# A change to a kernel

A Trainium2 kernel in raw Bass. Each change is traced through the code before it is run; then its result is given, and at the end why.

## The inputs

From the reference program:

~~~python
D_MODEL = 2048
BATCH = 1
SEQ = 256
DEPTH = 2
N_MIXERS = 2
N_RET_LAYERS = (DEPTH + 1) // 2
N_MLA_LAYERS = DEPTH // 2
EPS = 1e-6
ROPE_BASE = 10000.0
BLOCK = 128
RET_HEADS = 8
RET_DK = D_MODEL // RET_HEADS
RET_DV = 2 * RET_DK
RET_WIDTH = RET_HEADS * RET_DV
RET_QK = RET_HEADS * RET_DK
RET_IN = 2 * RET_QK + 2 * RET_WIDTH
MLA_HEADS = 16
MLA_NOPE = 128
MLA_ROPE = 64
MLA_V = 128
MLA_Q_RANK = 512
MLA_KV_RANK = 512
MLA_WIDTH = MLA_HEADS * MLA_V
MLA_IN = MLA_Q_RANK + MLA_KV_RANK + MLA_ROPE + MLA_WIDTH
DEPTH_2 = 1
HEAD_DIM = 64
N_FOX_HEADS = 16
N_DIL_HEADS = 16
FOX_WIDTH = N_FOX_HEADS * HEAD_DIM
DIL_WIDTH = N_DIL_HEADS * HEAD_DIM
MIX_WIDTH = FOX_WIDTH + DIL_WIDTH
ROPE_THETA = 500000.0
ROPE_DIM = HEAD_DIM // 4
DILATED_PAIRS = ((128, 1), (512, 4), (2048, 16))
Q_BLOCK = 128
PEER_HEADS = 8
PEER_N_KEYS = 128
PEER_N_EXPERTS = PEER_N_KEYS * PEER_N_KEYS
PEER_KEY_DIM = 256
PEER_HALF = PEER_KEY_DIM // 2
PEER_TOPK = 16
PEER_TOKEN_BLOCK = 128
def setup_inputs(seed=0):
    out = dict(first_inputs(seed))
    for name, value in second_inputs(seed + 1).items():
        if name != "x":
            out[name + "_2"] = value
    return out
def setup_inputs(seed=0):
    import zlib
    import numpy as np
    out = dict(_drawn_inputs(seed))
    spreads = {}
    factors = {'ada_b': 3.973,
     'ret_gn_g': 4.089,
     'mla_q_norm_g': 8.0,
     'mla_kv_norm_g': 7.938,
     'fox_out_gain_2': 19.013,
     'dil_out_gain_2': 18.431,
     'ffn_norm_gain_2': 34.31,
     'final_norm_gain_2': 7.443}
    for name, (base, spread) in spreads.items():
        noise = np.random.default_rng([zlib.crc32(name.encode()), seed]).standard_normal(out[name].shape)
        drawn = base * np.exp(spread * noise) if base else spread * noise
        out[name] = jnp.asarray(drawn.astype(out[name].dtype))
    for name, factor in factors.items():
        out[name] = (out[name] * factor).astype(out[name].dtype)
    return out
~~~

## The kernel

This version passes the check below. Parts that the changes do not touch are left out, as marked.

~~~python
from contextlib import ExitStack
import numpy as np
import concourse.bass as bass
from concourse import mybir
from concourse.alu_op_type import AluOpType as ALU
F = mybir.dt.float32
FR = mybir.dt.float32r
I32 = mybir.dt.int32
U32 = mybir.dt.uint32
ACT = mybir.ActivationFunctionType
AX = mybir.AxisListType
D = 2048
# ... lines 13 to 25 left out
K_ID, K_ONE, K_PM, K_PD, K_TRI = 0, 128, 256, 384, 512
# ... lines 27 to 79 left out
    def at(self, key):
        return self.sem, self.step * self.place[key]
    def to(self, key):
        self.made += 1
        assert self.place[key] == self.made, (key, self.made)
        return self.sem, self.step
# ... lines 86 to 88 left out
    def to(self):
        self.n += 1
        return self.sem, 1
    def at(self):
        return self.sem, self.n
def flat(x):
    return x.rearrange("p a b -> p (a b)")
def build(nc, A, out):
    ctx = ExitStack()
    with ctx:
        def sem(name):
            return ctx.enter_context(nc.semaphore(name))
        def sig(name, keys, step=1):
            return Sig(sem(name), keys, step)
# ... lines 103 to 112 left out
        ps = ctx.enter_context(nc.psum_tensor("ps", [128, 8, 512], F))
        bank = [ps[:, i, :] for i in range(8)]
        def at(off, *shape, of=arena):
            n = int(np.prod(shape))
            (lo_, _), seg = next((k, v) for k, v in of.items() if k[0] <= off and off + n <= k[1])
            a = seg[:, off - lo_:off - lo_ + n]
            if len(shape) == 2:
                a = a.rearrange("p (a b) -> p a b", a=shape[0])
            if len(shape) == 3:
                a = a.rearrange("p (a b c) -> p a b c", a=shape[0], b=shape[1])
            return a
        KB = 256
        X = at(0, 2, D)
        HT = (at(16 * KB, 16, 256, of=arena_r), at(32 * KB, 16, 256, of=arena_r))
        RAWS = 48 * KB
        HLS = 80 * KB
        YG = 112 * KB
        GBA = at(144 * KB, D)
        GBB = at(152 * KB, D)
        W = 160 * KB
        small = [192 * KB]
# ... lines 134 to 138 left out
        IDN = cst[:, K_ID:K_ID + 128]
        ONES = cst[:, K_ONE:K_ONE + 128]
# ... lines 141 to 170 left out
        YS = (at(16 * KB, 32, 256, of=arena_r), at(W, 32, 256, of=arena_r))
# ... lines 172 to 187 left out
        RAW = at(144 * KB, 512)
        RT = [at(144 * KB + 512 + 512 * i, 512) for i in range(2)]
        OS = (at(16 * KB, 16, 256, of=arena_r), at(32 * KB, 16, 256, of=arena_r))
# ... lines 191 to 194 left out
        RAW2 = [at(152 * KB, 512), at(144 * KB + 1408, 512)]
        RT2 = [at(152 * KB + 512 + 512 * i, 512) for i in range(2)]
        LF, LA, LM = (at(YG + 6144 + 256 * i, 256) for i in range(3))
        LT = at(152 * KB + 1536, 2, 128)
        NOT16 = st[:, 14:15]
        CN, CONE = at(144 * KB + 896, 256), at(144 * KB + 1152, 256)
# ... lines 201 to 205 left out
        XNT, HNG = at(144 * KB, 8, 256), at(144 * KB + 1792, 2, G1C)
# ... lines 207 to 213 left out
        scratch, kept, kept2 = column(W), column(192 * KB + K_DM), column(192 * KB + K_PM)
        CA, EQ = scratch(4, 256)[0], scratch(64, 16)[0]
        VAL, IDX, IDF = scratch(16, 16)[0], scratch(16, 16)[0], scratch(16, 16)[0]
        TV, TC = scratch(8, 16)[0], scratch(128)[0]
        WK = scratch(256)[0]
        II = [scratch(128)[0] for _ in range(2)]
        IF, scratch_end = zip(*[scratch(128) for _ in range(2)])
# ... lines 221 to 227 stand in the diff
        STEPN = kept(130)[0]
        STEP, NEG, POS = STEPN[:, 0:128], STEPN[:, 128:129], STEPN[:, 129:130]
        LESS = kept(128, of=arena_r)[0]
        IDR, kept_end = kept(128, of=arena_r)
# ... lines 232 to 234 left out
        ubuf = [at(W + G2C * i, G2C) for i in range(4)] + [HNG[:, i, 0:G2C] for i in range(2)] + [at(144 * KB, G2C)]
        sbuf = [[at(W + 8192 - n * (i + 1), n) for i in range(NS)] for n in (D1, D2)]
        big = nc.alloc_sbuf_tensor_at("big", [128, 32768], F, offset=base + 16 * 1024)[:, 0:32768]
        DH = big.rearrange("p (i t) -> p i t", t=256)
        I1_ORDER = [*range(64), *range(96, 128), *range(64, 96)]
        PH = [at(144 * KB + 512 * i, 4, 128) for i in range(2)]
# ... lines 241 to 246 stand in the diff
        def row_slot(n):
            r = max(i for i, (first, _) in enumerate(RINGS) if n >= first)
            return r, (n - RINGS[r][0]) % RINGS[r][1]
        def row_buf(n):
# ... lines 251 to 264 left out
        def addw(fns, n=1024):
            for fn in fns:
                plan.append(("w", n, fn, None))
                if ticks and sum(p[0] == "w" for p in plan) % 9 in (1, 3, 5, 7, 8):
# ... lines 269 to 370 left out
        before = {}
# ... lines 372 to 462 left out
        gate_in, gate_exp, gate_made = sig("gate_in", range(2)), sig("gate_exp", range(2)), sig("gate_made", range(2))
        rows_used = sig("rows_used", range(512))
        pairs64 = range(64)
# ... lines 466 to 479 stand in the diff
        built, stored = sig("built", fours), sig("stored", fours)
        block_used = sig("block_used", range(255))
        dense_made = sig("dense_made", range(4))
        gain_made = sig("gain_made", [0])
# ... lines 484 to 490 stand in the diff
            return bank[BANK_OF[x, p]]
        def raw_of(w):
            i = entry_of[w]
# ... lines 494 to 498 left out
        def bc2(a):
            return a.unsqueeze(1).broadcast_to([128, 2, 256])
        halves2 = ((0, 128), (128, 384))
        def mla_units(i):
            each = (0,) * 12 + (3, 3, 3, 3, 2, 2)
            return range(sum(each[:i]), sum(each[:i + 1]))
        def fox_units(i):
            each = (0,) * 9 + (1, 2, 1, 2, 1, 2, 1, 2, 1, 1, 1, 1)
# ... lines 507 to 513 stand in the diff
            def small_tensors():
                sp.dma_start(cst[:, K_ONE:K_DM], A["table"][:, K_ONE:K_DM]).then_inc(*d_cst.to("all"))
                r0 = 16
                for x, (name, n) in enumerate((("norm_g", 32), ("attn_norm_gain_2", 16), ("ffn_norm_gain_2", 16),
# ... lines 518 to 538 left out
            for b in range(256):
# ... lines 540 to 547 left out
                if b == 130:
                    sp.wait_ge(*picked.at((1, 31)))
# ... lines 550 to 559 left out
        def gpsimd(g):
# ... lines 561 to 564 left out
            g.dma_start(flat(DTAB), A["decay"]).then_inc(*d_dec.to("all"))
# ... lines 566 to 587 left out
        def scalar(s):
            steps = Chain(sem("act_steps"))
            def cast(w):
# ... lines 591 to 595 left out
                s.copy(hi_of(w), raw_of(w)).then_inc(*hi_made.to(w))
            def turn(x, p, scale, bias, dst):
                T = TC_[p % 2] if x == "C" else flat(XNT[:, 2 * p:2 * p + 2, :]) if x == "E" and p < 4 else TT[p % 2]
                if p % 2:
# ... lines 600 to 602 left out
                    for j in range(2):
                        k = 2 * p + j
                        o, i_, sc = T[:, j * 256:(j + 1) * 256], bank_of_pair(x, p)[:, j * 256:(j + 1) * 256], scale[:, k:k + 1]
                        if bias is None:
                            r = s.activation(o, i_, ACT.Copy, scale=sc)
                        else:
                            r = s.activation(o, i_, ACT.Identity, scale=sc, bias=bias[:, k:k + 1])
# ... lines 610 to 613 left out
                s.copy(flat(dst[0][:, 2 * p:2 * p + 2, :]), T).then_inc(*turn_hi.to((x, p)))
            def norm(x, col):
                s.activation(st[:, col:col + 2], st[:, col:col + 2], ACT.Sqrt, bias=epsc).then_inc(*root.to(x))
# ... lines 617 to 636 left out
            def gate_copy(y, g):
                s.wait_ge(*gate_sum.at((y, g)))
                s.copy((GBA, GBB)[y][:, g * 512:(g + 1) * 512], bank[7]).then_inc(*gate_row.to((y, g)))
# ... lines 640 to 645 left out
            def flip_copy(x, i):
# ... lines 647 to 649 left out
                s.copy(PTB[i % 2], bank[6][:, 0:384]).then_inc(*flip_copied.to((x, i)))
# ... lines 651 to 669 left out
            def v_copy(h):
# ... lines 671 to 673 left out
                for t in range(2):
                    s.wait_ge(*(used_up if t else first_bank).at(w))
                    s.copy(VV[:, t, :], bank[2 + t]).then_inc(*v_copied.to((h, t)))
            def g_act(h):
# ... lines 678 to 680 left out
                for p in range(2):
                    s.wait_ge(*(used_up if p else first_bank).at(w))
                    s.activation(flat(SG[:, 2 * p:2 * p + 2, :]), bank[4 + p], ACT.Silu).then_inc(*g_silu.to((h, p)))
            def ret_roots(h):
                for t in range(2):
                    s.wait_ge(*ret_var.at((h, t)))
                    s.activation(st[:, 8 + t:9 + t], mv[:, t, 1:2], ACT.Sqrt, bias=epsc).then_inc(*ret_root.to((h, t)))
# ... lines 688 to 705 left out
            def ret_slab(i):
# ... lines 707 to 709 left out
                s.copy(flat(YS[0])[:, sl], flat(YT)[:, sl]).then_inc(*slab_hi.to(("Y", i)))
# ... lines 711 to 727 left out
            for part in range(2):
# ... lines 729 to 733 left out
                for t in range(2):
# ... lines 735 to 739 left out
                    s.activation(st[:, c:c + 1], st[:, c:c + 1], ACT.Sqrt, bias=epsc).then_inc(*lat_root.to((part, t)))
# ... lines 741 to 756 left out
            s.copy(RAW[:, 0:256], bank[2][:, 0:256]).then_inc(*rot_copied.to("KR"))
            for g in range(1, 4):
                silu_gate(g)
            def lat_group(g):
# ... lines 761 to 763 left out
                for p in range(2):
                    s.wait_ge(*(used_up if p else first_bank).at(w0 + 1))
                    s.copy(flat(QN[a][:, 2 * p:2 * p + 2, :]), bank[p]).then_inc(*qn_copied.to((g, p)))
# ... lines 767 to 771 left out
                s.copy(RAW, bank[2]).then_inc(*rot_copied.to(("M", g)))
# ... lines 773 to 778 left out
                for t in range(2):
                    s.wait_ge(*(used_up if t else first_bank).at(w0 + 7))
                    s.copy(VM[a][:, t, :], bank[2 + t]).then_inc(*vm_copied.to((g, t)))
# ... lines 782 to 784 left out
            def slab(i):
                s.wait_ge(*att_out.at(("M", 4 * i + 3)))
                sl = slice(1024 * i, 1024 * i + 1024)
                s.copy(flat(OS[0])[:, sl], flat(SGM)[:, sl]).then_inc(*slab_hi.to(("S", i)))
# ... lines 789 to 814 left out
            for g in range(6):
# ... lines 816 to 828 left out
                if g == 1:
# ... lines 830 to 832 left out
                    s.activation(LA[0:16, :], LA[0:16, :], ACT.Ln, bias=1.0).then_inc(*forget_a.to("ln"))
            def dil_groups():
                k = 0
                for j, g in enumerate(DIL_ORDER):
# ... lines 837 to 842 left out
                    for p in range(2):
                        s.wait_ge(*(used_up if p else first_bank).at(w0 + 7))
                        if g < 4:
                            if k >= 2:
                                s.wait_ge(*rotated.at(("D", k - 2)))
                            s.copy(RAW2[k % 2], bank[b0 + p]).then_inc(*rot_copied.to(("D", k)))
                            k += 1
                        else:
                            s.copy(DV[:, p, (g - 4) * 512:(g - 3) * 512], bank[b0 + p]).then_inc(*dv_copied.to((g - 4, p)))
                    yield
            def mix_part(part):
                for t in range(2):
# ... lines 855 to 859 left out
                    s.activation(st[:, c:c + 1], st[:, c:c + 1], ACT.Sqrt, bias=epsc).then_inc(*mix_root.to((t, part)))
# ... lines 861 to 903 left out
            def sel_copy(t, g):
                s.wait_ge(*sel_scored.at((t, g)))
                s.wait_ge(*hn_made.at(1))
                s.copy(SC[t][:, g * 512:(g + 1) * 512], bank[4 + g]).then_inc(*sel_copied.to((t, g)))
            s.wait_ge(*turn_lo.at(("E", 7)))
            for g in range(4):
# ... lines 910 to 914 left out
                for p in range(2):
                    s.wait_ge(*(used_up if p else first_bank).at(PQW + 8 * g + 7))
                    c = 4 * g + 2 * p
                    s.copy(flat(QT[:, c:c + 2, :]), bank[2 * (g % 2) + p]).then_inc(*query_copied.to((g, p)))
# ... lines 919 to 924 left out
            s.copy(IDR, IDN).then_inc(*rounded.to(0))
            def picks(t):
                s.wait_ge(*gate_in.at(t))
                s.activation(GT[t], GT[t], ACT.Exp).then_inc(*gate_exp.to(t))
                s.copy(flat(EFR[t]), flat(EF[t])).then_inc(*picks_rounded.to(t))
                s.wait_ge(*picks_turned.at(t))
                s.mul(SECOND[t], bank[t][:, 0:128], -1.0).then_inc(*turned_read.to(t))
            for q in pairs64:
# ... lines 933 to 940 left out
                s.copy(flat(DH[:, i1:i1 + 2, :]), bank[4 + q % 4]).then_inc(*hid_stored.to(q))
            def pick_hot_(t, q):
                o = flat(PH[q % 2])
# ... lines 944 to 950 stand in the diff
                s.wait_ge(*rows_picked.at((t, q)))
# ... lines 952 to 960 stand in the diff
                    *stored.to((t, q)))
            def gelu(t):
                s.wait_ge(*hid_all.at(t))
                s.activation(HD[t], HD[t], ACT.Gelu_apprx_tanh).then_inc(*gelud.to(t))
            def coefficients(t):
                s.wait_ge(*coef_turned.at(t))
                s.copy(CFT[t], bank[5 * t][:, 0:128]).then_inc(*coef_copied.to(t))
            def first_tile(q):
                o2 = OH2[0]
                if q < 32:
                    if q:
                        s.wait_ge(*built.at((0, q - 1)))
                    for k in range(4):
                        c = 4 * q + k
                        r = s.activation(o2[:, k, :], STEP, ACT.Abs, bias=SECOND[0][:, c:c + 1])
                    r.then_inc(*less_read.to((0, q)))
                    s.wait_ge(*less_read.at((0, q)))
                    s.activation(flat(o2), flat(o2), ACT.Relu, scale=-1.0, bias=1.0).then_inc(*second_hot.to((0, q)))
                if q:
                    store(0, q - 1)
            def second_tile(q):
                o2 = flat(OH2[q % 2])
                if q < 32:
                    s.wait_ge(*compared.at((1, q)))
                    s.wait_ge(*built.at(fours[max(31, 30 + q)]))
                    s.activation(o2, bank[2 + q % 2], ACT.Abs).then_inc(*less_read.to((1, q)))
                    s.wait_ge(*less_read.at((1, q)))
                    s.activation(o2, o2, ACT.Relu, scale=-1.0, bias=1.0).then_inc(*second_hot.to((1, q)))
# ... lines 989 to 993 left out
                    rows_copy(0, q - 1)
            for q in range(33):
                if q < 32:
# ... lines 997 to 1014 stand in the diff
                second_tile(q)
            s.wait_ge(*dense_made.at(3))
            for t in range(2):
# ... lines 1018 to 1029 left out
            for t in range(2):
                s.wait_ge(*last_sum.at(t))
                s.activation(st[:, 30 + t:31 + t], st[:, 30 + t:31 + t], ACT.Sqrt, bias=epsc).then_inc(*last_root.to(t))
        def vector(v):
# ... lines 1034 to 1047 left out
            def first_products(i, q, k):
# ... lines 1049 to 1055 left out
                else:
                    last = max(j for j in range(k) if j not in TENSOR_K)
                    v.wait_ge(*ada_v.at(entry_of_mod[q, last]))
                    r = v.scalar_tensor_tensor(out=acc, in0=w, scalar=c, in1=acc, op0=ALU.mult, op1=ALU.add)
                r.then_inc(*ada_v.to(i))
            def first_modulation(q):
                m, c = (x[:, 0:32].rearrange("p (s n) -> p s n", s=2)[:, :, 4 * q:4 * q + 4] for x in (mod, colB))
                v.wait_ge(*summed.at(("first", q)))
                v.tensor_tensor(m, bank[6 + q % 2][:, 0:8].rearrange("p (s n) -> p s n", s=2), c,
                                ALU.add).then_inc(*modded.to(("first", q)))
            def ada(i, layer, g, u):
# ... lines 1067 to 1072 left out
                for k in (2 * u, 2 * u + 1):
# ... lines 1074 to 1076 left out
                    else:
                        r = v.scalar_tensor_tensor(out=acc[h], in0=w, scalar=cact[:, k:k + 1], in1=acc[h],
                                                   op0=ALU.mult, op1=ALU.add)
                r.then_inc(*ada_v.to(i))
            def modulation(layer, g):
                c = layer * 48 + g * 4
                v.wait_ge(*summed.at((layer, g)))
                v.tensor_tensor(mod[:, c:c + 4], bank[7][:, 0:4], colB[:, c:c + 4], ALU.add).then_inc(*modded.to((layer, g)))
# ... lines 1085 to 1089 left out
            def turn(x, p, scale, bias, dst):
                T = TC_[p % 2] if x == "C" else flat(XNT[:, 2 * p:2 * p + 2, :]) if x == "E" and p < 4 else TT[p % 2]
                if p % 2 == 0:
# ... lines 1093 to 1095 left out
                    for j in range(2):
                        k = 2 * p + j
                        o, i_, sc = T[:, j * 256:(j + 1) * 256], bank_of_pair(x, p)[:, j * 256:(j + 1) * 256], scale[:, k:k + 1]
                        if bias is None:
                            r = v.tensor_scalar(o, i_, sc, None, ALU.mult)
                        else:
                            r = v.tensor_scalar(o, i_, sc, bias[:, k:k + 1], ALU.mult, ALU.add)
                    r.then_inc(*turn_v.to((x, p)))
                v.wait_ge(*turn_hi.at((x, p)))
                h, l = (flat(d[:, 2 * p:2 * p + 2, :]) for d in dst)
# ... lines 1106 to 1113 left out
            def mean_square(x, col, last):
                v.wait_ge(*last)
                v.tensor_reduce(st[:, col:col + 2], SQ, AX.X, ALU.add).then_inc(*mean_sq.to(x))
# ... lines 1117 to 1125 left out
            def project_out(x, w0, units, gate, done=0):
                for n in range(4):
# ... lines 1128 to 1130 left out
                    for t in range(2):
# ... lines 1132 to 1141 left out
                        v.tensor_tensor(xs, o, xs, ALU.add).then_inc(*out_added.to((x, n, t)))
# ... lines 1143 to 1150 left out
            def rotate(key, b, m, dst, co, si, raw, rt, sc):
# ... lines 1152 to 1163 left out
                if sc is None:
                    v.tensor_tensor(dst, rt[0][:, 0:n], rt[1][:, 0:n], ALU.add).then_inc(*rotated.to(key))
                else:
                    v.tensor_tensor(rt[0][:, 0:n], rt[0][:, 0:n], rt[1][:, 0:n], ALU.add).then_inc(*steps.to())
# ... lines 1168 to 1184 left out
            def trig():
# ... lines 1186 to 1189 left out
                for j in range(2):
# ... lines 1191 to 1193 left out
                    for sh in (0.25, 0.0):
                        v.wait_ge(*steps.at())
                        v.tensor_scalar(KK, AN, TWO_PI_INV, sh, ALU.mult, ALU.add).then_inc(*steps.to())
                        yield
                        v.wait_ge(*steps.at())
                        v.tensor_scalar(KK, KK, MAGIC, None, ALU.add).then_inc(*steps.to())
# ... lines 1200 to 1203 left out
                        for c, other in ((C1, AN), (C2, RR), (C3, RR)):
                            v.wait_ge(*steps.at())
                            v.scalar_tensor_tensor(out=RR, in0=KK, scalar=-c, in1=other, op0=ALU.mult,
                                                   op1=ALU.add).then_inc(*steps.to())
                            yield
                        if sh:
                            v.wait_ge(*steps.at())
                            v.tensor_scalar(RR, RR, 1.5707963267948966, None, ALU.add).then_inc(*steps.to())
# ... lines 1212 to 1225 left out
            for q in range(4):
# ... lines 1227 to 1230 left out
                v.scalar_tensor_tensor(out=gs[:, c], in0=mod[:, 16 + 4 * q:20 + 4 * q], scalar=1.0,
                                       in1=colA[:, 16 + 4 * q:20 + 4 * q], op0=ALU.add, op1=ALU.mult).then_inc(*gains.to(("N0", q)))
# ... lines 1233 to 1243 left out
            def qk_rotate(h):
                w = 13 if h == 0 else 24 * h + 7
                for part in range(2):
# ... lines 1247 to 1256 left out
                    v.tensor_tensor(QK[:, 2 * part + 1, :], T1[:, 1, :], T2[:, 0, :], ALU.add).then_inc(*qk_rot.to((h, part)))
# ... lines 1258 to 1324 left out
            v.scalar_tensor_tensor(out=gs, in0=mod[:, 64:80], scalar=1.0, in1=colA[:, 32:48],
                                   op0=ALU.add, op1=ALU.mult).then_inc(*gains.to("N1"))
# ... lines 1327 to 1359 left out
            def lat_group(g):
# ... lines 1361 to 1370 left out
                for p in range(2):
                    v.wait_ge(*(used_up if p else first_bank).at(w0 + 5))
                    v.tensor_copy(flat(KN[a][:, 2 * p:2 * p + 2, :]), bank[p]).then_inc(*kn_copied.to((g, p)))
# ... lines 1374 to 1385 left out
            def mla_add(n):
                for t in range(2):
# ... lines 1388 to 1393 left out
                    v.tensor_tensor(xs, o, xs, ALU.add).then_inc(*half_added.to(("O2", n, t)))
# ... lines 1395 to 1422 left out
            v.tensor_reduce(st[:, 12:14], SQG, AX.X, ALU.add).then_inc(*steps.to())
            v.wait_ge(*steps.at())
            v.tensor_scalar(st[:, 10:12], st[:, 10:12], EPS, None, ALU.add).then_inc(*steps.to())
            v.wait_ge(*steps.at())
            v.scalar_tensor_tensor(out=st[:, 12:14], in0=st[:, 10:12], scalar=EPS, in1=st[:, 12:14], op0=ALU.mult,
                                   op1=ALU.add).then_inc(*mean_sq.to("F"))
# ... lines 1429 to 1436 left out
            for g in range(6):
# ... lines 1438 to 1444 left out
                if g == 1:
                    v.wait_ge(*used_up.at(LFW + 1))
                    v.wait_ge(*d_fb.at("all"))
                    v.tensor_scalar(LF[0:16, :], bank[7][0:16, 0:256], fb[0:16, 0:1], None, ALU.add).then_inc(*forget_v.to("read"))
# ... lines 1449 to 1456 left out
                if g == 4:
# ... lines 1458 to 1463 left out
                    v.tensor_scalar(NOT16, TRI[:, 15:16], -1.0, 1.0, ALU.mult, ALU.add).then_inc(*forget_v.to("copied"))
# ... lines 1465 to 1468 left out
            v.tensor_scalar(CONE, CN, TRI[:, 15:16], NOT16, ALU.mult, ALU.add).then_inc(*gate_sides.to("ones"))
            def gate_side(i):
                if i >= 3:
                    v.wait_ge(*scored.at(("X", i - 3)))
                v.tensor_scalar(GATE[i % 3], CN, IDN[:, 16 + i:17 + i], IDN[:, i:i + 1], ALU.mult, ALU.add).then_inc(
# ... lines 1474 to 1512 left out
            def fox_add(n):
                for t in range(2):
                    xs = X[:, t, n * 512:(n + 1) * 512]
                    v.wait_ge(*(used_up if t else first_bank).at(O3 + 4 * n + 3))
                    v.tensor_tensor(xs, bank[2 * (n % 2) + t], xs, ALU.add).then_inc(*half_added.to(("O3", n, t)))
# ... lines 1518 to 1552 left out
            for n in range(4):
                for u in range(4 - (n == 3)):
                    step(O3 + 16 + 4 * n + u)
                for t in range(2):
# ... lines 1557 to 1559 left out
                    v.tensor_tensor(xs, bank[2 * (n % 2) + t], xs, ALU.add).then_inc(*out_added.to(("O3", n, t)))
# ... lines 1561 to 1563 left out
            for p in range(8):
                turn("E", p, colA[:, 64:80], None, HT)
                if p < 4:
                    v.wait_ge(*key_turned.at(p))
                    v.tensor_copy(flat(KT[:, 4 * p:4 * p + 4, :]), bank[4 + p]).then_inc(*key_copied.to(p))
# ... lines 1569 to 1589 left out
            def select(t):
                for f in range(2):
# ... lines 1592 to 1602 left out
                    v.tensor_tensor(CA.rearrange("p h (i j) -> p h i j", i=16),
                                    V2[:, :, 0, :].unsqueeze(3).broadcast_to([128, 4, 16, 16]),
                                    V2[:, :, 1, :].unsqueeze(2).broadcast_to([128, 4, 16, 16]), ALU.add).then_inc(*steps.to())
# ... lines 1606 to 1616 left out
                    for p in range(2):
# ... lines 1618 to 1621 left out
                        v.tensor_tensor(EQ, IF[p][:, s6].unsqueeze(2).broadcast_to([128, 64, 16]),
                                        IOTA.unsqueeze(1).broadcast_to([128, 64, 16]), ALU.is_equal).then_inc(*steps.to())
                        yield
                        v.wait_ge(*steps.at())
                        v.tensor_tensor(E4, E4, I2[:, :, p, :].unsqueeze(2).broadcast_to([128, 4, 16, 16]),
# ... lines 1627 to 1629 left out
                        v.tensor_reduce(EF[t][:, p, s6], EQ, AX.X, ALU.add).then_inc(*steps.to())
                        yield
                    v.wait_ge(*steps.at())
                    v.scalar_tensor_tensor(out=EI[t][:, s6].bitcast(U32), in0=EF[t][:, 0, s6], scalar=128.0,
                                           in1=EF[t][:, 1, s6],
                                           op0=ALU.mult, op1=ALU.add).then_inc(*chosen.to((t, f)))
                    v.wait_ge(*chosen.at((t, f)))
                    yield
                v.tensor_tensor(GT[t], TV, TV[:, :, 0:1].broadcast_to([128, 8, 16]), ALU.subtract).then_inc(*gate_in.to(t))
                yield
            def gates(t):
                v.wait_ge(*gate_exp.at(t))
                v.tensor_reduce(GS, GT[t], AX.X, ALU.add).then_inc(*steps.to())
# ... lines 1643 to 1645 left out
                v.tensor_tensor(GT[t], GT[t], GS.unsqueeze(2).broadcast_to([128, 8, 16]), ALU.mult).then_inc(*gate_made.to(t))
# ... lines 1647 to 1660 left out
            while left:
                next(choice)
                left -= 1
            def pick(t, q):
# ... lines 1665 to 1677 stand in the diff
                v.wait_ge(*coef_made.at(t))
            def first_ones(t, q):
                if q == 0:
                    v.wait_ge(*coef_copied.at(t))
                j = 32 * t + q - (2 if t and q else 1)
                if j >= 0:
                    v.wait_ge(*built.at(fours[j]))
                v.wait_ge(*compared.at((t, q)))
                v.scalar_tensor_tensor(out=OH1[t * (q % 2)], in0=bank[t * (q % 2)].rearrange("p (t i) -> p t i", t=4), scalar=0.0,
                                       in1=CFT[t][:, 4 * q:4 * q + 4].unsqueeze(2).broadcast_to([128, 4, 128]),
                                       op0=ALU.is_equal, op1=ALU.mult).then_inc(*first_hot.to((t, q)))
            for n in range(256):
# ... lines 1690 to 1693 left out
                v.wait_ge(*d_row[row_slot(n)[1]].at(n))
                v.tensor_tensor_reduce(row_buf(n), row_buf(n), HNG[:, t, :], 1.0, 0.0, ALU.mult, ALU.add,
                                       HD[t][:, j:j + 1]).then_inc(*rows_used.to(n))
                if n in (64, 100):
# ... lines 1698 to 1704 stand in the diff
                for q in range(64):
                    if PICK_AT[q] == n:
                        pick(*fours[q])
            def add_row(n):
                t, j = n // 128, n % 128
                v.wait_ge(*d_row[row_slot(256 + n)[1]].at(256 + n))
                if n:
# ... lines 1712 to 1722 stand in the diff
            for n in range(3, 256):
                add_row(n)
                if n < 35:
                    first_ones(1, n - 3)
            for t in range(2):
                for b in range(2):
                    xs = X[:, t, b * H2C:(b + 1) * H2C]
                    v.wait_ge(*dense_made.at(2 * t + b))
                    v.tensor_tensor(xs, bank[2 * t + b][:, 0:H2C], xs, ALU.add).then_inc(*dense_added.to(2 * t + b))
            v.wait_ge(*gain_made.at(0))
            for t in range(2):
                v.wait_ge(*last_sq.at(t))
                v.tensor_reduce(st[:, 30 + t:31 + t], st[:, 24 + 3 * t:27 + 3 * t], AX.X, ALU.add).then_inc(*last_sum.to(t))
# ... lines 1736 to 1745 left out
        def tensor(pe):
            free = [None] * 8
            def take(b):
                if free[b]:
                    pe.wait_ge(*free[b])
            def three(o, l, r, start, stop):
                (lh, ll), (rh, rl) = l, r
                pe.matmul(o, lh, rh, start=start, stop=False, skip_group_check=True)
                pe.matmul(o, lh, rl, start=False, stop=False, skip_group_check=True)
                return pe.matmul(o, ll, rh, start=False, stop=stop, skip_group_check=True)
# ... lines 1756 to 1784 left out
            def first_direct(q, k):
# ... lines 1786 to 1789 left out
                for m in range(8):
                    r = pe.matmul(bank[6 + q % 2][:, m:m + 1], raws[i % 8][:, m * 128:(m + 1) * 128], cact[:, k:k + 1],
                                  start=k == TENSOR_K[0] and m == 0, stop=False, skip_group_check=True)
                r.then_inc(*mod_t.to(i))
            def first_sum(q):
                pe.wait_ge(*ada_v.at(entry_of_mod[q, 14]))
                for m in range(8):
                    r = pe.matmul(bank[6 + q % 2][:, m:m + 1], mod_acc[q][:, m * 128:(m + 1) * 128], ONES[:, 0:1],
                                  start=False, stop=True, skip_group_check=True)
                r.then_inc(*summed.to(("first", q)))
                free[6 + q % 2] = modded.at(("first", q))
            def ada_sum(layer, g):
# ... lines 1802 to 1804 left out
                for m in range(4):
                    ms_ = slice(m * 128, (m + 1) * 128)
                    b = bank[7][:, m:m + 1]
                    pe.matmul(b, acc[0][:, ms_], ONES[:, 0:1], start=True, stop=False)
                    r = pe.matmul(b, acc[1][:, ms_], ONES[:, 0:1], start=False, stop=True)
# ... lines 1810 to 1814 left out
            def turn(x, p, src, ready):
                b = BANK_OF[x, p]
                take(b)
                for t in range(2):
                    pe.wait_ge(*ready(t, 2 * p))
                    for j in range(2):
                        k = 2 * p + j
                        r = pe.transpose(bank[b][:, j * 256 + t * 128:j * 256 + t * 128 + 128], src[:, t, k * 128:(k + 1) * 128], IDN)
# ... lines 1823 to 1844 left out
            def gate_rows(y, g):
# ... lines 1846 to 1848 left out
                pe.matmul(bank[7], ONES, flat(DG), start=True, stop=True).then_inc(*gate_sum.to((y, g)))
                free[7] = gate_row.at((y, g))
            pe.wait_ge(*d_first.at(1))
            pe.transpose(bank[1][:, 0:16], ROWA[0:16, :], IDN[0:16, 0:16]).then_inc(*cols.to("c"))
# ... lines 1853 to 1858 left out
            pe.transpose(bank[0][:, 128:256], ROWB, IDN).then_inc(*cols.to("all"))
# ... lines 1860 to 2201 left out
            for g in range(4):
# ... lines 2203 to 2205 left out
                for j in range(4):
                    c = 4 * (g % 2) + j
                    r = pe.transpose(bank[4 + g][:, j * 128:(j + 1) * 128], wk[:, c * 128:(c + 1) * 128], IDN)
# ... lines 2209 to 2236 left out
            def turn_picks(t):
                pe.wait_ge(*chosen.at((t, 1)))
                take(t)
                pe.transpose(bank[t][:, 0:128], EF[t][:, 1, :], IDN).then_inc(*picks_turned.to(t))
                free[t] = turned_read.at(t)
            for q in pairs64:
# ... lines 2243 to 2250 left out
                        r = pe.matmul(bank[4 + q % 4][:, j * 256:(j + 1) * 256], w[:, k, :], XNT[:, k, :],
                                      start=k == 0, stop=k == D1 // 128 - 1)
                    r.then_inc(*block_used.to(b))
                free[4 + q % 4] = hid_stored.at(q)
# ... lines 2255 to 2260 stand in the diff
                                  EFR[t][:, 1, :], start=True, stop=True)
                r.then_inc(*spread.to((t, q)))
                free[2] = spread_read.at((t, q))
            def less(t, q, p, b):
                take(b)
                pe.matmul(bank[b], EFR[t][:, p, :], IDR[:, 4 * q:4 * q + 4].unsqueeze(2).broadcast_to([128, 4, 128]),
# ... lines 2267 to 2295 stand in the diff
                pe.transpose(bank[5 * t][:, 0:128], HD[t], IDN).then_inc(*coef_turned.to(t))
                free[5 * t] = coef_copied.at(t)
            def compare(t, q):
                b = t * (q % 2)
                r = less(t, q, 0, b)
                free[b] = first_hot.at((t, q))
                if t:
                    r = less(t, q, 1, 2 + b)
                    free[2 + b] = less_read.at((t, q))
                r.then_inc(*compared.to((t, q)))
            def build_(t, q):
                b = 6 + q % 2
                take(b)
                pe.wait_ge(*first_hot.at((t, q)))
                pe.wait_ge(*second_hot.at((t, q)))
                o1, o2 = (OH1[q % 2], OH2[q % 2]) if t else (OH1[0], OH2[0])
                for k in range(4):
                    r = pe.matmul(bank[b][:, k * 128:(k + 1) * 128], o1[:, k, :], o2[:, k, :], start=True, stop=True)
                r.then_inc(*built.to((t, q)))
                free[b] = stored.at((t, q))
            pe.wait_ge(*rounded.at(0))
            pe.wait_ge(*hid_stored.at(63))
# ... lines 2318 to 2325 left out
            spread_(1, 0)
            add_picked(0, 30)
            for q in range(32):
                if q < 31:
# ... lines 2330 to 2347 stand in the diff
                    compare(0, q + 1)
            turn_coef(1)
            compare(1, 0)
            for q in range(32):
                if q < 31:
                    compare(1, q + 1)
                build_(1, q)
# ... lines 2355 to 2357 left out
            for n in range(16):
                r = pe.matmul(bank[4 + n // 4][:, (n % 4) * 128:(n % 4 + 1) * 128], IDN[0:16, n:n + 1].broadcast_to([16, 128]),
# ... lines 2360 to 2405 left out
~~~

## The check

Each version is built for the chip and then run in the instruction-level simulator with its race detector on. The run must end, and the outputs must be finite and agree with the reference within bounds. A version can fail by a data race, a semaphore race, a deadlock, NaN or inf, wrong values, a read of memory that it has not written, or a refusal by the build. The simulator fills memory that was never written with NaN and refuses most reads of bytes that still belong to an earlier tile.

## Change 1, to the kernel above

~~~diff
--- before.py
+++ after.py
@@ -221,7 +221,7 @@
         assert scratch_end[1] <= W + 4352
         EI, GT, HD = ([kept2(*n)[0] for _ in range(2)] for n in ((128,), (8, 16), (128,)))
         EF = [kept(2, 128)[0] for _ in range(2)]
-        SL = CFT = [EF[0][:, t, :] for t in range(2)]
+        CFT = [EF[0][:, t, :] for t in range(2)]
         GS = kept(8)[0]
         EFR = [kept(2, 128, of=arena_r)[0] for _ in range(2)]
         SECOND = [kept(128)[0] for _ in range(2)]
@@ -241,6 +241,7 @@
         OH1, OH2 = [at(kept_end, 4, 128), PH[0]], [at(144 * KB + 1024, 4, 128), PH[1]]
         assert kept_end + 512 <= LBO + 4 * 384 + 360
         G16 = at(144 * KB + 1536, 128)
+        WINDOW = at(144 * KB + 1536, 255)
         SQE = at(16 * KB, G2C)
         PR = [at(W + 4608 + 512 * i, 512) for i in range(3)]
         CO = [DH[:, :, 128 * t:128 * (t + 1)] for t in range(2)]
@@ -466,14 +467,13 @@
         hid_stored = sig("hid_stored", pairs64)
         picks_turned, turned_read = sig("picks_turned", range(2)), sig("turned_read", range(2))
         hid_all = sig("hid_all", range(2))
-        picked_turned = sig("picked_turned", range(2))
         gelud, coef_made = sig("gelud", range(2)), sig("coef_made", range(2))
         rounded, picks_rounded = sig("rounded", [0]), sig("picks_rounded", range(2))
         coef_turned, coef_copied = sig("coef_turned", range(2)), sig("coef_copied", range(2))
         fours = [(t, q) for t in range(2) for q in range(32)]
         spread, spread_read, pick_hot = sig("spread", fours), sig("spread_read", fours), sig("pick_hot", fours)
         rows_picked = sig("rows_picked", fours)
-        rows_copied = sig("rows_copied", fours[:33] + [("sum", 0)] + fours[33:] + [("sum", 1)])
+        rows_copied = sig("rows_copied", fours)
         multiplied, picked = sig("multiplied", fours), sig("picked", fours)
         first_hot = sig("first_hot", fours)
         compared, less_read, second_hot = sig("compared", fours), sig("less_read", fours), sig("second_hot", fours)
@@ -484,7 +484,8 @@
         dense_added = sig("dense_added", range(4))
         last_sq, last_sum = sig("last_sq", range(2)), sig("last_sum", range(2))
         last_root, last_made = sig("last_root", range(2)), sig("last_made", range(2))
-        SUMS = [bank[5][:, 128 * t + 128:128 * t + 256] for t in range(2)]
+        SUMS = bank[5][:, 0:128]
+        BOTH = [ps[:, b:b + 2, :].rearrange("p b (k h i) -> p (b k) h i", k=2, h=2) for b in (1, 6)]
         BANK_OF = {(x, p): 4 + p % 2 if x == "N0" else (6, 7, 0, 1)[p] if x == "C" else p for x, p in pairs}
         GATE_BANK, FOX_BANK = (4, 6, 4, 6), (0, 2, 4, 6, 0, 2)
         def bank_of_pair(x, p):
@@ -507,7 +508,7 @@
             return range(sum(each[:i]), sum(each[:i + 1])) if 0 <= i < 21 else ()
         down_rows, up_rows, down_blocks, up_blocks = A["down_rows"], A["up_rows"], A["down_blocks"], A["up_blocks"]
         PICK_AT = [146 + 5 * q // 4 for q in range(32)] + [187 + 2 * q for q in range(32)]
-        HOT_AT = [194 + 2 * q for q in range(28)] + [251]
+        HOT_AT = [192 + 2 * q for q in range(29)] + [250, 252]
         def sync(sp):
             sp.dma_start(ROWA[0:16, :], A["c"].rearrange("a (n p) -> (a n) p", p=128)).then_inc(*d_first.to(0))
             sp.dma_start(IDN, A["table"][:, K_ID:K_ID + 128]).then_inc(*d_first.to(1))
@@ -944,7 +945,11 @@
                 s.wait_ge(*spread.at((t, q)))
                 if fours.index((t, q)) >= 2:
                     s.wait_ge(*rows_picked.at(fours[32 * t + q - 2]))
-                s.activation(o, bank[2], ACT.Abs, bias=NEG).then_inc(*spread_read.to((t, q)))
+                if t:
+                    r = s.activation(o, bank[2], ACT.Abs, bias=NEG)
+                else:
+                    r = s.activation(PH[q % 2], BOTH[q % 2][:, :, 1, :], ACT.Abs, bias=NEG)
+                r.then_inc(*spread_read.to((t, q)))
                 s.wait_ge(*spread_read.at((t, q)))
                 s.activation(o, o, ACT.Relu, scale=-1.0, bias=1.0).then_inc(*pick_hot.to((t, q)))
             def rows_copy(t, q):
@@ -952,9 +957,6 @@
                 if 32 * t + q >= 3:
                     s.wait_ge(*picked.at(fours[32 * t + q - 3]))
                 s.copy(PR[(32 * t + q) % 3], bank[3 + q % 2]).then_inc(*rows_copied.to((t, q)))
-            def sums_copy(t):
-                s.wait_ge(*picked.at((t, 31)))
-                s.copy(SL[t], SUMS[t]).then_inc(*rows_copied.to(("sum", t)))
             def store(t, q):
                 s.wait_ge(*built.at((t, q)))
                 s.copy(CO[t][:, :, 4 * q:4 * q + 4], bank[6 + q % 2].rearrange("p (t i) -> p i t", t=4)).then_inc(
@@ -997,18 +999,14 @@
                     pick_hot_(1, q)
                 rows_copy(*fours[31 + q])
                 if q == 1:
-                    sums_copy(0)
-                if q == 2:
                     gelu(0)
-                if q == 4:
+                if q == 3:
                     coefficients(0)
-                if q >= 4:
-                    first_tile(q - 4)
-            sums_copy(1)
-            first_tile(29)
+                if q >= 3:
+                    first_tile(q - 3)
             first_tile(30)
+            first_tile(31)
             gelu(1)
-            first_tile(31)
             first_tile(32)
             coefficients(1)
             for q in range(33):
@@ -1665,13 +1663,24 @@
                 if q == 0:
                     v.wait_ge(*turned_read.at(t))
                 o = PR[(32 * t + q) % 3]
+                if (t, q) == (0, 0):
+                    v.wait_ge(*hid_stored.at(63))
+                    v.memset(WINDOW, 0.0).then_inc(*steps.to())
+                    v.wait_ge(*steps.at())
+                    v.memset(WINDOW[:, 127:128], 1.0).then_inc(*steps.to())
+                    v.wait_ge(*steps.at())
                 v.wait_ge(*rows_copied.at((t, q)))
-                v.scalar_tensor_tensor(out=o, in0=bank[1 if t else q % 2], scalar=POS, in1=o, op0=ALU.is_equal,
-                                       op1=ALU.mult).then_inc(*multiplied.to((t, q)))
+                if t:
+                    r = v.scalar_tensor_tensor(out=o, in0=bank[1], scalar=POS, in1=o, op0=ALU.is_equal, op1=ALU.mult)
+                else:
+                    o4 = o.rearrange("p (k i) -> p k i", k=4)
+                    r = v.scalar_tensor_tensor(out=o4, in0=BOTH[q % 2][:, :, 0, :], scalar=POS, in1=o4, op0=ALU.is_equal,
+                                               op1=ALU.mult)
+                r.then_inc(*multiplied.to((t, q)))
             def hidden(t):
                 v.wait_ge(*rows_used.at(128 * t + 127))
-                v.wait_ge(*picked_turned.at(t))
-                v.tensor_tensor(HD[t], HD[t], bank[5 * t][:, 0:128], ALU.add).then_inc(*hid_all.to(t))
+                v.wait_ge(*picked.at((t, 31)))
+                v.tensor_tensor(HD[t], HD[t], SUMS, ALU.add).then_inc(*hid_all.to(t))
             def coefficients(t):
                 v.wait_ge(*gelud.at(t))
                 v.tensor_tensor(HD[t], HD[t], flat(GT[t]), ALU.mult).then_inc(*coef_made.to(t))
@@ -1698,7 +1707,7 @@
                     gates((64, 100).index(n))
                 if n == 188:
                     hidden(0)
-                if n == 192:
+                if n == 190:
                     coefficients(0)
                 if n in HOT_AT:
                     first_ones(0, HOT_AT.index(n))
@@ -1712,11 +1721,9 @@
                     v.wait_ge(*rows_used.at(256 + n - 1))
                 v.scalar_tensor_tensor(out=X[:, t, D2:], in0=row_buf(256 + n), scalar=HD[t][:, j:j + 1], in1=X[:, t, D2:],
                                        op0=ALU.mult, op1=ALU.add).then_inc(*rows_used.to(256 + n))
-            first_ones(0, 29)
             hidden(1)
-            first_ones(0, 30)
+            first_ones(0, 31)
             add_row(0)
-            first_ones(0, 31)
             coefficients(1)
             add_row(1)
             add_row(2)
@@ -2255,6 +2262,15 @@
             def spread_(t, q):
                 if q == 0:
                     pe.wait_ge(*picks_rounded.at(t))
+                if t == 0:
+                    b = (1, 6)[q % 2]
+                    take(b)
+                    for k in range(4):
+                        r = pe.matmul(flat(BOTH[q % 2][:, k]), IDR[:, 4 * q + k:4 * q + k + 1].broadcast_to([128, 128]),
+                                      flat(EFR[0]), start=True, stop=True)
+                    r.then_inc(*spread.to((t, q)))
+                    free[b] = free[b + 1] = multiplied.at((t, q))
+                    return
                 take(2)
                 for k in range(4):
                     r = pe.matmul(bank[2][:, k * 128:(k + 1) * 128], IDR[:, 4 * q + k:4 * q + k + 1].broadcast_to([128, 128]),
@@ -2267,29 +2283,29 @@
                           start=True, stop=False)
                 return pe.matmul(bank[b], IDR, LESS.unsqueeze(1).broadcast_to([128, 4, 128]), start=False, stop=True)
             def pick_rows(t, q):
-                b, b1 = 3 + q % 2, 1 if t else q % 2
+                b = 3 + q % 2
                 take(b)
                 pe.wait_ge(*pick_hot.at((t, q)))
                 for k in range(4):
-                    pe.matmul(bank[b][:, k * 128:(k + 1) * 128], DH[:, :, 128 * t + 4 * q + k], PH[q % 2][:, k, :],
+                    r = pe.matmul(bank[b][:, k * 128:(k + 1) * 128], DH[:, :, 128 * t + 4 * q + k], PH[q % 2][:, k, :],
                               start=True, stop=True)
-                take(b1)
-                for k in range(4):
-                    r = pe.matmul(bank[b1][:, k * 128:(k + 1) * 128], IDR[:, 4 * q + k:4 * q + k + 1].broadcast_to([128, 128]),
-                                  EFR[t][:, 0, :], start=True, stop=True)
+                if t:
+                    take(1)
+                    for k in range(4):
+                        r = pe.matmul(bank[1][:, k * 128:(k + 1) * 128], IDR[:, 4 * q + k:4 * q + k + 1].broadcast_to([128, 128]),
+                                      EFR[t][:, 0, :], start=True, stop=True)
+                    free[1] = multiplied.at((t, q))
                 r.then_inc(*rows_picked.to((t, q)))
-                free[b1], free[b] = multiplied.at((t, q)), rows_copied.at((t, q))
+                free[b] = rows_copied.at((t, q))
             def add_picked(t, q):
                 pe.wait_ge(*multiplied.at((t, q)))
                 for k in range(4):
-                    r = pe.matmul(SUMS[t][:, 4 * q + k:4 * q + k + 1], PR[(32 * t + q) % 3][:, k * 128:(k + 1) * 128],
-                                  ONES[:, 0:1], start=True, stop=True)
+                    n = 4 * q + k
+                    r = pe.matmul(SUMS, WINDOW[:, 127 - n:255 - n], PR[(32 * t + q) % 3][:, k * 128:(k + 1) * 128],
+                                  start=n == 0, stop=n == 127, skip_group_check=True)
                 r.then_inc(*picked.to((t, q)))
-            def turn_picked(t):
-                take(5 * t)
-                pe.wait_ge(*rows_copied.at(("sum", t)))
-                pe.transpose(bank[5 * t][:, 0:128], SL[t], IDN).then_inc(*picked_turned.to(t))
-                free[5 * t] = hid_all.at(t)
+                if q == 31:
+                    free[5] = hid_all.at(t)
             def turn_coef(t):
                 take(5 * t)
                 pe.wait_ge(*coef_made.at(t))
@@ -2330,18 +2346,15 @@
                     spread_(1, q + 1)
                 pick_rows(1, q)
                 if q == 1:
-                    turn_picked(0)
+                    take(5)
                 add_picked(*fours[31 + q])
-                if q == 3:
+                if q == 2:
                     turn_coef(0)
                     compare(0, 0)
-                if q >= 4:
-                    build_(0, q - 4)
-                    compare(0, q - 3)
+                if q >= 3:
+                    build_(0, q - 3)
+                    compare(0, q - 2)
             add_picked(1, 31)
-            build_(0, 28)
-            compare(0, 29)
-            turn_picked(1)
             for q in (29, 30, 31):
                 build_(0, q)
                 if q < 31:
~~~

### Trace

1. Hunks in order.
- `SL` alias dropped; `CFT` stays on `EF[0]`.
- New `WINDOW` at `144 * KB + 1536`, 255 words, same start as `G16`.
- `picked_turned` removed; `rows_copied` loses its "sum" keys.
- `SUMS` becomes `bank[5][:, 0:128]`; `BOTH` views banks 1-2 and 6-7 as [128, 4, 2, 128].
- `HOT_AT` grows from 29 to 31 entries.
- `pick_hot_`, t=0: reads `BOTH[q % 2][:, :, 1, :]`.
- `sums_copy` removed; ScalarE loop moved one trip earlier.
- `pick`: memsets of `WINDOW`; t=0 reads `BOTH[..][:, :, 0, :]`. `hidden` waits on `picked`, reads `SUMS`.
- VectorE `coefficients(0)` at n=190; tail reordered.
- `spread_`, t=0: writes `BOTH`, sets `free[b]`, `free[b + 1]`.
- `pick_rows`: second matmul set only for t=1. `add_picked` accumulates 128 matmuls into `SUMS`. `turn_picked` removed.
- TensorE loop moved one trip earlier.

2. Two engines on the banks of `BOTH`. `"p b (k h i) -> p (b k) h i"` with k=2, h=2 gives i=128. Index k=0,1 lies in bank b, k=2,3 in bank b+1; h=0 and h=1 are neighbouring 128-column pieces of the same banks, over all 128 partitions. ScalarE reads h=1 after `s.wait_ge(*spread.at((t, q)))`. VectorE reads h=0 after `v.wait_ge(*rows_copied.at((t, q)))`. Can the two reads overlap? The Trainium skill, "PSUM — Partial Sum Buffer", states that any two engines on one bank and quadrant collide, reads included. The chain for one q is `spread_read`, the Relu, `pick_hot`, `pick_rows`, `rows_picked`, `rows_copy`, `rows_copied`. ScalarE's read has completed before VectorE's starts. For q+1 ScalarE reads the other pair: q=0 banks 1-2, q=1 banks 6-7, q=31 banks 6-7. For q+2 the write waits `take(b)` on `multiplied(0, q)`, which follows both reads. No overlap.

3. First use of those banks. `spread_(0, 0)` runs `take(1)` only, yet writes banks 1 and 2; `spread_(0, 1)` runs `take(6)` only, yet writes banks 6 and 7. Is bank 7 free? Its last reader is `hid_stored` q=63 (`bank[4 + 63 % 4]`), and `pe.wait_ge(*hid_stored.at(63))` precedes the section. Bank 2: the old `spread_(0, 0)` ran `take(2)`; that wait is gone. The last printed ScalarE reader of bank 2 is the `query_copied` copy for g=2, p=0, earlier on the ScalarE stream than the 64 `hid_stored` copies. Bank 1: `free[1] = turned_read.at(1)` if `turn_picks(1)` has run. Its call site and the t=0 loop (lines 2318 to 2325) are left out. `spread_(1, 0)` runs `take(2)`, now `multiplied(0, 30)`, covering the last even trip.

4. Later takes. `build_(0, 0)` takes bank 6 on `multiplied(0, 31)`, `build_(0, 1)` bank 7 on the same value. `pick_rows(1, 0)` takes bank 1 on `multiplied(0, 30)`. Then VectorE reads bank 1 for (1, 0) at n=187, after `pick(0, 31)` at n=146+155//4=184. Each bank passes on through a wait.

5. `WINDOW` bytes. It covers words 1536 to 1790 of the 144 KB region. `HNG` starts at 1792; `OH2[0]` covers 1024 to 1535; `PH` covers 0 to 1023. `XNT` covers 0 to 2047 and is read by the pairs64 matmuls; `v.wait_ge(*hid_stored.at(63))` precedes the first memset. The seventh `ubuf` entry and the uses of `G16` overlap too, but their lines are left out. The `gain_made` signal is consumed only after the last `add_row`. The two memsets are chained by `steps`, and TensorE reads `WINDOW` only after `multiplied(0, 0)`, issued after the third wait. Does hoisting `hid_stored(63)` block? `pick(0, 0)` already needed `rows_copied(0, 0)`, which lies behind TensorE's same wait.

6. Values of `add_picked`. For n=0 the slice is `WINDOW[:, 127:255]`, with ones in local column 0; n=64 gives 63:191, ones in column 64; n=127 gives 0:128, ones in column 127. All are in bounds. Output row n receives the partition sums of the `PR` block, other rows get zero added. The old code wrote column n with rows i, then transposed to [n, i]. The new `SUMS[n, i]` equals that directly. `flat(EFR[0])` is 256 wide, so h=1 is `EFR[0][:, 1, :]` and h=0 is `EFR[0][:, 0, :]`, as the old spreads supplied. Each output of 256 fp32 stays inside one bank; operand dtypes are those of the old matmuls.

7. The open accumulation group in bank 5. The same PSUM skill page warns that a `first_mm` matmul or transpose in the bank clears the written bits of an open group. Group 0 runs from (0, 0) to (0, 31). Printed writers in that time use banks 1, 2, 6, 7, 3, 4. Group 1 runs from loop q=1 (`fours[32]`) to `add_picked(1, 31)`. Inside it, `turn_coef(0)` writes bank 0, `compare(0, ·)` has b=0, `build_` uses banks 6-7, `pick_rows` banks 1, 3, 4. `turn_coef(1)` writes bank 5 only after `take(5)` on `hid_all(1)`. The restart of `SUMS` at q=1 follows `take(5)`, with `free[5] = hid_all.at(0)` set by `add_picked(0, 31)` at q=0. The group stays intact.

8. Signal order. `first_hot`: `HOT_AT` has 29+2=31 entries, 192 to 248, 250, 252, giving keys 0 to 30; key 31 follows in the tail. ScalarE `first_tile(q - 3)` for q=3 to 32 covers 0 to 29, then 30, 31, 32. TensorE `build_(0, q - 3)` for q=3 to 31 covers 0 to 28, `compare` 1 to 29, then builds 29 to 31 and compares 30, 31. All keys are issued in order.

9. Deadlock, first trips. VectorE picks (1, q) at n=187+2q.
- n=187: `pick(1, 0)` needs TensorE q=0 and ScalarE q=1 `rows_copy`; both are reachable.
- n=188: `hidden(0)` needs `picked(0, 31)` from TensorE q=0. It releases `take(5)` at q=1 and `gelu(0)` at ScalarE q=1.
- n=189: `pick(1, 1)` needs `pick_rows(1, 1)`, which precedes `take(5)`.
- n=190: `coefficients(0)` needs `gelud(0)`; it releases `turn_coef(0)` at TensorE q=2.
- n=191: `pick(1, 2)` needs ScalarE q=3 `rows_copy`, which precedes `coefficients(0)` there; `pick_hot_(1, 3)` before it needs `spread(1, 3)`, first in TensorE q=2.
- n=192: `first_ones(0, 0)` needs `coef_copied(0)` and `compared(0, 0)`, from TensorE q=2, whose `take(0)` waits on `coef_copied(0)` from ScalarE q=3. No cycle.

10. Middle and last trips. `first_ones(0, j)` at n=192+2j needs `built(0, j-1)` and `compared(0, j)` from TensorE q=j+2, which needs `multiplied(1, j+1)` at n=189+2j. For j=15: n=222 against 219. For j=29 at n=250: TensorE q=31 needs `first_hot(0, 28)` at n=248. For j=30 at n=252: `built(0, 29)` follows `add_picked(1, 31)`, needing `multiplied(1, 31)` at n=249, and `first_tile(29)` at ScalarE q=32. `hidden(1)` precedes `first_ones(0, 31)`; `gelu(1)` follows `first_tile(31)`, which waits `built(0, 30)`, needing only n=252. Every wait is met by an earlier index.

11. Removed waits. `sums_copy` wrote `SL`, the bytes of `EF[0]`; now `CFT[0]` is their first overwrite, far behind `picks_rounded` and `chosen`. `free[0]` for `turn_coef(0)` is `turned_read(0)`; `hidden` no longer reads bank 0. `rows_copy` keeps its `picked` wait for the `PR` ring.

12. Weighing. No printed line yields a race, cycle or wrong value. The riskiest new accesses are the shared reads of `BOTH`, closed by `v.wait_ge(*rows_copied.at((t, q)))`, and the `WINDOW` memset over `XNT`, closed by `v.wait_ge(*hid_stored.at(63))`. The remaining doubt lies in the omitted uses of `G16`, `ubuf` and the t=0 loop. The forecast is a pass.

Verdict before the run: it passes the check (chance of passing: 72 in 100).

### Result

The version passed the check.

## Why change 1 passed

A near version failed with a data race:

~~~text
PsumBankConflict: PSUM bank conflict (core 0): DVE READ(ps) and the earlier PE WRITE(ps) both use PSUM bank 2, partitions 0-31, and nothing orders them: the earlier instruction is PE instruction #12147 and engine DVE is only synchronized with PE instructions through #12135.
Prior Instruction I-27429 :  PE Matmult out=[dt.float32@ps_set+1408:[[4096, 128], [1, 128]]] in=[dt.float32r@r192_61_set+1946:[[3840, 128], [1, 128]], dt.float32r@r192_61_set+2591:[[3840, 128], [0, 128]]] start_tensor_calc=True stop_tensor_calc=True tile_size=(128, 128) tile_position=(0, 0)  update:S[spread]++1
[cut]
~~~

From that version to this one:

~~~diff
--- before.py
+++ after.py
@@ -2270,5 +2270,5 @@
                                       flat(EFR[0]), start=True, stop=True)
                     r.then_inc(*spread.to((t, q)))
-                    free[b] = multiplied.at((t, q))
+                    free[b] = free[b + 1] = multiplied.at((t, q))
                     return
                 take(2)
~~~

The change holds because every bank of `BOTH` passes on through a wait. `BOTH[0]` spans banks 1 and 2, and VectorE's `pick(0, q)` reads both for even q. The weakest place is the hand-over to t=1. `spread_(1, 0)` writes bank 2 and is issued before `add_picked(0, 30)`, which waits on `multiplied(0, 30)`. Only its own `take(2)` can order it behind `pick(0, 30)`. The line `free[b] = free[b + 1] = multiplied.at((t, q))` gives `free[2]` that value.

The near version set only `free[b]`, so `take(2)` met an older signal. The message's matmul writes 128 columns at offset 1408 = 2 × 512 + 384 and increments `spread`. That is the k=3 matmul of the t=1 path, since the t=0 outputs are 256 wide. The pair is `spread_(1, 0)` and `pick(0, 30)`: later t=1 spreads follow `add_picked(0, 30)`, and `pick(0, 28)` is already ordered by the `take(1)` of `spread_(0, 30)`.

The rule comes from the Trainium skill, "PSUM — Partial Sum Buffer": two engines on one bank and quadrant must be ordered by a semaphore, and a collision raises an error and corrupts reads. The message applies the same rule. On a chip (not run) the write could also replace columns 0:128 and 256:384 of bank 2 before VectorE reads them.

Before the change, VectorE's t=0 picks read banks 0 and 1, so `spread_read` sufficed for bank 2.

The trace in hindsight. The forecast was right, and step 3 decided it: `spread_(1, 0)` takes bank 2 on `multiplied(0, 30)`. Step 12 did not rank that line among the riskiest.

Step 3 is false in "copy for g=2, p=0": `bank[2 * (g % 2) + p]` gives bank 0 there, and the last such reader of bank 2 is g=3, p=0. The argument is unaffected.

Steps 3 and 11 rested on the left-out t=0 loop and `turn_picks` call sites. Step 5's overlap with the seventh `ubuf` entry is false if the entries are disjoint: `HNG[:, 1, 0:G2C]` starts at word 1792 + `G1C` and must end by `W` at word 4096, with `G2C` at most `G1C`, so `G2C` is at most 1152 and the entry ends before `WINDOW` starts at 1536. The pass settles those doubts and the one over `G16` for the simulator; the chip was not run.

To carry over. When a change widens a PSUM view over two banks or gives a bank a new reader, check that the release signal is recorded for each bank. Then find the next writer of each bank, especially at the hand-over to a loop that uses the banks singly.
